# A change to a kernel

A Trainium2 kernel in raw Bass. Each change is traced through the code before it is run; then its result is given, and at the end why.

## The inputs

From the reference program:

~~~python
D_MODEL = 1024
BATCH = 1
SEQ = 1024
DEPTH = 1
GRID_W = 64
CTX_LEN = 256
H_A = 8
KV_A = 2
G_A = H_A // KV_A
DH_A = 64
WINDOW = 128
BLOCK = 128
BAND = BLOCK + 2 * WINDOW
H_B = 8
NOPE_B = 64
ROPE_B = 32
V_B = 64
Q_RANK = 384
KV_RANK = 256
MLA_SCALE = (NOPE_B + ROPE_B) ** -0.5
W_QA = H_A * DH_A
W_KA = KV_A * DH_A
W_VA = KV_A * DH_A
IN_WIDTHS = (W_QA, W_KA, W_VA, Q_RANK, KV_RANK, ROPE_B)
IN_DIM = sum(IN_WIDTHS)
SPLIT_POINTS = tuple(int(v) for v in np.cumsum(IN_WIDTHS)[:-1])
MIX_DIM = H_A * DH_A + H_B * V_B
N_EXPERTS = 16
CAP_FACTOR = 2
D_FF = 512
ROPE_BASE = 10000.0
EPS = 1e-6
CHUNK = 64
GDN_HEADS = 4
GDN_DK = 128
GDN_DV = 128
GDN_CONV = 4
ATT_HEADS = 8
ATT_DH = 64
ATT_BAND = 9
REL_CLIP = 128
D_FF_2 = 2816
FFN_CONV = 3
KEY_A = GDN_HEADS * GDN_DK
VAL_A = GDN_HEADS * GDN_DV
WIDTH_B = ATT_HEADS * ATT_DH
IN_SIZES = (KEY_A, KEY_A, VAL_A, VAL_A, GDN_HEADS, GDN_HEADS,
            WIDTH_B, WIDTH_B, WIDTH_B, D_MODEL, D_MODEL)
D_IN = sum(IN_SIZES)
def setup_inputs(seed=0):
    out = dict(first_inputs(seed))
    for name, value in second_inputs(seed + 1).items():
        if name != "x":
            out[name + "_2"] = value
    return out
def setup_inputs(seed=0):
    import zlib
    import numpy as np
    out = dict(_drawn_inputs(seed))
    spreads = {}
    factors = {'ctx': 2.696,
     'b_mod': 6.66,
     'norm_attn': 8.0,
     'norm_ffn': 6.896,
     'sink': 8.0,
     'q_norm': 8.0,
     'kv_norm': 8.0,
     'w_q_up': 2.856,
     'norm_mix_w_2': 4.714,
     'gdn_norm_w_2': 7.558,
     'norm_ffn_w_2': 13.36,
     'conv_ffn_b_2': 14.256,
     'norm_final_w_2': 7.48,
     'rel_bias_2': 3.419}
    for name, (base, spread) in spreads.items():
        noise = np.random.default_rng([zlib.crc32(name.encode()), seed]).standard_normal(out[name].shape)
        drawn = base * np.exp(spread * noise) if base else spread * noise
        out[name] = __import__('jax').numpy.asarray(drawn.astype(out[name].dtype))
    for name, factor in factors.items():
        out[name] = (out[name] * factor).astype(out[name].dtype)
    return out
~~~

## The kernel

This version passes the check below. Parts that the changes do not touch are left out, as marked.

~~~python
import numpy as np
import concourse.bass as bass
from concourse import mybir
F32 = mybir.dt.float32
BF16 = mybir.dt.bfloat16
U32 = mybir.dt.uint32
I32 = mybir.dt.int32
ALU = mybir.AluOpType
ACT = mybir.ActivationFunctionType
AX = mybir.AxisListType
P = 128
D = 1024
KD = D // P
SEQ, CTX = 1024, 256
NT, NC = SEQ // P, CTX // P
NK = NT + NC
BANK = 512
# ... lines 18 to 28 left out
GH, GDK = 4, 128
CHUNK = 64
# ... lines 31 to 36 left out
        self.eng, self.sem, self.n = eng, sem, 0
# ... lines 38 to 48 left out
        self.ps = nc.alloc_psum_tensor("banks", [P, 8 * BANK], F32)
# ... lines 50 to 52 left out
    def sem(self, name):
        self.mine.append(self.nc.alloc_semaphore(name))
        return self.mine[-1]
# ... lines 56 to 61 left out
    def area(self, name, at, *shape, dtype=F32, parts=P):
        n = int(np.prod(shape)) * (2 if dtype == BF16 else 4) // 4
        assert at + n <= self.words, (name, at, n, self.words)
        return self.nc.alloc_sbuf_tensor_at(name, [parts, *shape], dtype, offset=self.base + 4 * at)
    def bank(self, b, n=BANK):
        return self.ps[:, BANK * b:BANK * b + n]
# ... lines 68 to 102 left out
def mod_sums(nc, out, silu, w):
    for q in range(KD):
        last = nc.tensor.matmul(out[32 * (q % 4):32 * (q % 4) + 32, :], silu[:, q, :], w[:, q, :], start=q < 4, stop=q >= 4, skip_group_check=True)
    return last
def first_rows(c, k, d, x, ring, part):
    nc = c.nc
    cond_in, early_in, wm_in = c.sem("cond_in"), c.sem("constants_in"), [c.sem(f"wmod_in{i}") for i in range(4)]
    cleared, silu, sums, copied, columns, link, scales = (c.sem(f"mod_{s}") for s in ("cleared", "silu", "sums", "copied", "columns", "link", "scales"))
    squared, rooted, inverted, normed, turned, by_act, by_dve = (
        c.sem(f"rows_{s}") for s in ("squared", "rooted", "inverted", "normed", "turned", "by_act", "by_dve"))
# ... lines 113 to 119 left out
    with nc.Block(no_gpsimd_drain=True) as block:
# ... lines 121 to 183 left out
        def _(dve):
# ... lines 185 to 197 left out
            def turned_out(i):
                t0, n, q = groups[i]
# ... lines 200 to 212 left out
                turned_out(i)
# ... lines 214 to 227 stand in the diff
        @block.tensor
        def _(pe):
            def side_sums(s):
                pe.wait_ge(wm_in, 16 * (s - FIRST + 1))
                if s > FIRST:
                    pe.wait_ge(part_out, s - FIRST)
# ... lines 234 to 246 left out
            for t in range(NK):
# ... lines 248 to 253 left out
                for i, a, b in cuts:
                    if t == 0:
                        pe.wait_ge(k.w_in_in[i], 16)
                    for q in range(KD):
# ... lines 258 to 266 stand in the diff
            step = Chain(dve, turn)
# ... lines 268 to 279 left out
            def side_copy(s):
                dve.wait_ge(sums, s - FIRST + 1)
                if s > FIRST:
                    dve.wait_ge(picked, s - FIRST)
                nc.vector.tensor_copy(part[:, :], c.bank(3)).then_inc(part_out, 1)
            def side_mod(s):
                dve.wait_ge(picked, s - FIRST + 1)
                if s < 8:
# ... lines 288 to 294 stand in the diff
                    nc.vector.scalar_tensor_tensor(k.scale_f[:, :], k.mod[:, 24:32, 0], 1.0, k.norm_ffn[:, :], ALU.add, ALU.mult)
            dve.wait_ge(k.late_in, 16 * len(k.late_constants))
            for t in range(NK):
# ... lines 298 to 302 left out
                if t < NT:
                    rotate(k.qk_tok[:, t, 0:512], c.ps[:, (t % 2) * SET:(t % 2) * SET + 512], k.tmp[:, 0:512], k.rope_a[:, t], 8, 16).then_inc(vec, 1)
                    dve.wait_ge(copied, t + 1)
                    rotate(k.qk_tok[:, t, 512:640], raw[:, 0:128], k.tmp[:, 512:640], k.rope_a[:, t], 2, 16).then_inc(vec, 1)
                    rotate(kr, raw[:, 512:544], k.tmp[:, 640:672], k.rope_b[:, t], 1, 8).then_inc(vec, 1)
                else:
                    dve.wait_ge(copied, t + 1)
                    nc.vector.tensor_copy(k.qk_tok[:, t, 512:640], raw[:, 0:128]).then_inc(vec, 1)
# ... lines 311 to 319 stand in the diff
            n_sq = 0
# ... lines 321 to 347 left out
def project_up(c, k, d, which):
    nc = c.nc
    mm, act_done, vec, kr, link = (c.sem(f"up{which}_{s}") for s in ("product", "copied", "rotated", "shared", "link"))
# ... lines 351 to 416 left out
    scored, apart, negmax, exped, sunk, turned, out_act, out_dve, rowed, mixed, spread, scaled, link = (
        c.sem(f"{name}_{s}") for s in ("scored", "apart", "negmax", "exped", "sunk", "turned", "out_act", "out_dve", "rowed",
                                       "mixed", "spread", "scaled", "link"))
    prob, probT, col, wide, pre = bufs
# ... lines 421 to 434 left out
        at = SET * BANK * (u % 2) + e * second(u) + a
        return c.ps[:, at:at + m]
    def both(u):
        at = SET * BANK * (u % 2)
# ... lines 439 to 450 left out
        at = BANK * (TURN + use_of_product[v] % 2)
        return c.ps[:, at:at + P], c.ps[:, at + P:at + 2 * P]
    def turn_bank(g, m):
        at = BANK * (TURN + use_of_piece[g] % 2)
# ... lines 455 to 589 left out
def attend_latent(c, k, name, heads, bufs, before=None):
    nc = c.nc
    scored, negmax, exped, turned, out_act, out_dve, rowed, mixed, spread, scaled, link = (
        c.sem(f"{name}_{s}") for s in ("scored", "negmax", "exped", "turned", "out_act", "out_dve", "rowed", "mixed", "spread",
                                       "scaled", "link"))
    prob, probT, col, wide = bufs
# ... lines 596 to 600 left out
        at = W * (u % 2)
# ... lines 602 to 605 left out
        at = 7 * BANK
# ... lines 607 to 609 left out
        at = BANK * (TURN + (3 * u + i) % 2)
# ... lines 611 to 726 left out
    F = k.F
    x_all = c.area("x_all", F, NK, D)
    k.hT = c.area("hT", F + 10240, KD, SEQ)
    k.hcT = c.area("hcT", F + 18432, KD, CTX)
    k.w_in = [c.area(f"w_in{i}", F + 20480 + 4096 * i, KD, n) for i, n in enumerate((512, 512, W_IN - 1024))]
    k.junk = k.tmp
# ... lines 733 to 744 left out
    k.junk = c.area("junk_in", F + 44032, D)
# ... lines 746 to 753 left out
    for t0 in (0, 4):
# ... lines 755 to 818 left out
def mix_and_route(c, k, d):
    nc = c.nc
    product, gated, summed, squared, rooted, inverted, normed, turned, h_by_act, h_by_dve, logits = (
        c.sem(f"mix_{s}") for s in ("product", "gated", "summed", "squared", "rooted", "inverted", "normed", "turned", "h_by_act", "h_by_dve",
                                    "logits"))
    shifted, exped, soft, lists, ranked, listed, link = (
        c.sem(f"route_{s}") for s in ("shifted", "exped", "soft", "lists", "ranked", "listed", "link"))
    xn_out, y_out, router_in = [c.sem(f"xn_out{i}") for i in range(4)], c.sem("x1_out"), c.sem("router_in")
    x1, xn, h2T, junk, stat = k.x1, k.xn, k.h2T, k.junk, k.stat
# ... lines 828 to 833 stand in the diff
    with nc.Block(no_gpsimd_drain=True) as block:
        @block.sync
        def _(sp):
# ... lines 837 to 841 left out
            sp.dma_start(wg[0][:, :, :], d["w_gate"][0]).then_inc(k.wg_in[0], 16)
# ... lines 843 to 856 stand in the diff
            sp.dma_start(wd[2][:, :, :], d["w_down"][2]).then_inc(k.wd_in[2], 16)
# ... lines 858 to 860 left out
        def _(pe):
# ... lines 862 to 905 left out
            pe.wait_ge(soft, 2)
# ... lines 907 to 912 stand in the diff
                last.then_inc(listed, 1)
        @block.scalar
        def _(act):
# ... lines 916 to 932 left out
            for t in range(NT + 1):
# ... lines 934 to 937 left out
                if t < NT:
# ... lines 939 to 941 left out
                    nc.scalar.activation(junk[:, :], x1[:, t, :], ACT.Square, scale=D ** -0.5, accum_out=stat[:, 0, t:t + 1]).then_inc(squared, 1)
                    act.wait_ge(squared, t + 1)
# ... lines 944 to 946 left out
                if t == 7:
# ... lines 948 to 953 stand in the diff
# ... lines 954 to 1039 left out
    x, xT, act_out, h, hT, y = k.moe
    wg, wu, wd = k.expert_w
# ... lines 1042 to 1166 left out
    squared, weighed, weighed_sq, rooted, inverted, scaled, passed, rooted2, inverted2, normed, turned, by_act, by_dve = (
        c.sem(f"join_{s}") for s in ("squared", "weighed", "weighed_squared", "rooted", "inverted", "scaled", "passed", "rooted2", "inverted2",
                                     "normed", "turned", "by_act", "by_dve"))
# ... lines 1170 to 1268 left out
def first_experts(c, k, d):
    nc, F = c.nc, k.F
# ... lines 1271 to 1273 left out
    at = F + 23552
    k.route = (c.area("aff", at, 4, 32 + NE), c.area("affT", at + 192, BANK, parts=32 + NE), c.area("top_vals", at + 704, CAP, parts=32 + NE),
               c.area("top_idx", at + 832, CAP, dtype=U32, parts=32 + NE), c.area("top_idx_f", at + 960, CAP, parts=32 + NE),
# ... lines 1277 to 1283 stand in the diff
    k.y_dram = nc.dram_tensor("expert_sums", (SEQ, D), F32).ap()
    k.norm_rows_in = c.kept_sem("norm_rows_in")
    k.wg_in, k.wd_in = [c.sem(f"wg_in{i}") for i in range(3)], [c.sem(f"wd_in{i}") for i in range(3)]
# ... lines 1287 to 1303 left out
class Filler:
    def __init__(self, c, k, hT, ring, stage, qkT, d, last_kept):
        self.c, self.k, self.hT, self.ring, self.stage, self.qkT, self.d = c, k, hT, ring, stage, qkT, d
        self.kept = last_kept
        self.product, self.copied = c.sem("side_product"), c.sem("side_copied")
        self.w_in, self.stored = [c.sem(f"side_w_in{i}") for i in range(2)], [c.sem(f"side_stored{i}") for i in range(2)]
# ... lines 1310 to 1312 left out
        at = max(self.points.values(), default=0)
# ... lines 1314 to 1316 left out
    def multiply(self, pe, key):
        nc = self.c.nc
        while self.n < self.points[key]:
            f, half, q = self.n // 16, self.n // 8 % 2, self.n % 8
            u = self.n // 8
            if q == 0:
                if half == 0:
                    pe.wait_ge(self.w_in[f % 2], 16 * (f // 2 + 1))
                if u >= 2:
                    pe.wait_ge(self.copied, u - 1)
            last = nc.tensor.matmul(self.c.bank(6 + half), self.ring[:, f % 2, q, :], self.hT[:, q, BANK * half:BANK * half + BANK],
                                    start=q == 0, stop=q == 7)
            if q == 7:
                last.then_inc(self.product, 1)
            self.n += 1
# ... lines 1332 to 1352 left out
def delta_gate_rows(c, k, d, hT, w_z, w_ba, ba_rows, z, w_v, T, T3):
# ... lines 1354 to 1356 left out
    product, copied, weighed, stored = (c.sem(f"z_{s}") for s in ("product", "copied", "weighed", "stored"))
    with nc.Block(no_gpsimd_drain=True) as block:
# ... lines 1359 to 1399 left out
        def _(dve):
            nc.vector.tensor_tensor(T[:, 0, :, :], B12, B11, ALU.subtract).then_inc(rows_summed, 1)
            dve.wait_ge(rows_summed, 1)
            nc.vector.tensor_tensor(T[:, 1, :, :], B22, T[:, 0, :, :], ALU.subtract).then_inc(rows_summed, 1)
            nc.vector.tensor_tensor(T3[:, :, :], B22, B12, ALU.subtract).then_inc(rows_summed, 1)
            dve.wait_ge(rows_summed, 2)
            nc.vector.tensor_tensor(T[:, 2, :, :], T[:, 1, :, :], B21, ALU.subtract).then_inc(rows_summed, 1)
# ... lines 1407 to 1413 stand in the diff
        c.sem(f"feat_{s}") for s in ("product", "w_summed", "first_out", "corner_out", "combined", "tapped", "convolved", "ready", "squared",
                                     "summed"))
    K, N, H = 4, 6, BANK
    B11, B21, B22 = (hT[:, 4 * a:4 * a + 4, H * b:H * b + H] for a, b in ((0, 0), (1, 0), (1, 1)))
    T1, T2, T4 = (T[:, i, :, :] for i in range(3))
# ... lines 1419 to 1424 stand in the diff
        return S[f % 2][:, i, :, :]
# ... lines 1426 to 1433 left out
        at = (2 * f + g) * K + K - 1 - j
        return k.conv_taps[:, at:at + 1]
    with nc.Block(no_gpsimd_drain=True) as block:
# ... lines 1437 to 1442 left out
        def _(pool):
            def weight_sums(f):
# ... lines 1445 to 1452 left out
                nc.gpsimd.tensor_tensor(sum_of(f, 2), block_of(f, 0, 1), sum_of(f, 1), ALU.subtract).then_inc(w_summed, 1)
            weight_sums(0)
            weight_sums(1)
            for f in range(N):
                if f < 4:
                    for g in range(2 * f, 2 * f + 2):
# ... lines 1459 to 1465 stand in the diff
        @block.tensor
        def _(pe):
            for f in range(N):
                pe.wait_ge(w_in[f % 2], 16 * (f // 2 + 1))
# ... lines 1470 to 1509 left out
        def _(act):
            for f in range(N):
# ... lines 1512 to 1519 left out
                if 1 <= f < 5:
# ... lines 1521 to 1523 left out
                    nc.scalar.activation(rows[:, :], c.bank(7), ACT.Identity).then_inc(rows_out, 1)
                act.wait_ge(corner_out, f + 1)
                for g in range(2):
                    act.wait_ge(combined, 6 * f + 5 + g)
                    if f:
                        act.wait_ge(ready, 2 * f - 1 + g)
# ... lines 1530 to 1536 stand in the diff
                dve.wait_ge(tapped, 2 * f + g + 1)
# ... lines 1538 to 1542 left out
            for f in range(N):
# ... lines 1544 to 1558 left out
                taps(f, 0)
                dve.wait_ge(made, ready_product(f, 4))
# ... lines 1561 to 1567 stand in the diff
                                                                                          "scaled"))
    copied, turned, used, stored, link = (c.sem(f"tokens_{s}") for s in ("copied", "turned", "used", "stored", "link"))
    product = k.v_made
    G = k.gates
    T = NT * GH
# ... lines 1573 to 1578 stand in the diff
            for f in range(2):
                fill.load_weights(sp, f)
            for t in range(NT):
                sp.wait_ge(copied, t + 1)
# ... lines 1583 to 1585 left out
        def _(pe):
# ... lines 1587 to 1595 stand in the diff
                    pe.wait_ge(copied, t - 1)
# ... lines 1597 to 1639 left out
        def _(dve):
# ... lines 1641 to 1662 left out
            step(nc.vector.tensor_copy(k.chunk_decay[:, :, :], c.bank(7)[:, 2 * T:4 * T].rearrange("p (r n) -> p r n", r=2)))
            dve.sem_inc(exponents, 1)
            dve.wait_ge(scaled, 1)
            for t in range(NT):
                dve.wait_ge(turned, t + 1)
                for to, b, r in ((kd, 2, G_KD), (kbg, 2, G_KBG), (vb, 3, G_BETA)):
                    nc.vector.tensor_tensor(to[:, t], hd(c.bank(b + 2 * (t % 2))), col(r, t), ALU.mult).then_inc(used, 1)
def decay_rows(nc, k, step, gtri, gK, gQ, t):
    g = k.gates
    hd = lambda x: x.rearrange("p (h n) -> p h n", h=GH)
    wide = lambda x: x[:, :].unsqueeze(1).to_broadcast([P, GH, CHUNK])
    col = lambda r: g[:, r, GH * t:GH * t + GH].unsqueeze(2).to_broadcast([P, GH, CHUNK])
    step.put(nc.gpsimd.tensor_tensor(hd(gtri[:, :]), wide(k.tri_c), col(G_G), ALU.mult))
    step.put(nc.gpsimd.tensor_tensor(hd(gK[:, t % 2, :]), wide(k.ident_c), col(G_DK), ALU.mult))
# ... lines 1677 to 1683 stand in the diff
                                    "z", "sub", "final", "uv_out", "wt_out", "link"))
    gtri, gK, gQ, EK, EQ, LT, Lm, U, X, T = w
    LV, RING, C = 6, 4, CHUNK
    W = GH * C
    def bank(t, b, n=W):
        return c.bank(3 * (t % 2) + b, n)
    def hd(x):
        return x.rearrange("p (h n) -> p h n", h=GH)
    def own(x, h, r):
        return x[C * r:C * r + C, C * h:C * h + C]
# ... lines 1694 to 1698 left out
    for i in range(NT // 2):
        fill.plan([((i, "made"), 4), ((i, "paired"), 2), ((i, "one"), 1)])
        for l in range(1, LV):
            fill.plan([((i, l, "t1"), 1), ((i, l, "z"), 1)])
        fill.plan([((i, "fin"), 3)])
# ... lines 1704 to 1709 stand in the diff
        @block.gpsimd
# ... lines 1711 to 1734 left out
        def _(pe):
            for i, pair in enumerate(pairs):
                for t in pair:
# ... lines 1738 to 1744 left out
                    for h, r, rows in each_chunk():
                        tokens = slice(P * t + C * r, P * t + C * r + C)
                        last = nc.tensor.matmul(own(bank(t, 1), h, r), kT[:, h, tokens], kT[:, h, tokens], start=True, stop=True)
                    last.then_inc(made, 1)
                fill.multiply(pe, (i, "made"))
                for t in pair:
# ... lines 1751 to 1757 stand in the diff
                    pe.wait_ge(masked, masked_upto(t, 0))
# ... lines 1759 to 1786 left out
                for t in pair:
                    pe.wait_ge(sub, at_level(t, LV - 1) + 1)
                    for h, r, rows in each_chunk():
                        nc.tensor.matmul(bank(t, 1, BANK)[rows, P * h:P * h + P], own(U[:, t % 2, :], h, r), vb[rows, t, h, :], start=True, stop=True)
                    for r in range(2):
                        for h in range(GH):
                            rows = slice(C * r, C * r + C)
                            last = nc.tensor.matmul(bank(t, 2 * r)[:, C * h:C * h + C], kbg[rows, t, h, :], own(U[:, t % 2, :], h, r), start=True,
                                                    stop=True)
                    last.then_inc(fin, 1)
                fill.multiply(pe, (i, "fin"))
        @block.scalar
# ... lines 1799 to 1821 left out
        def _(dve):
            wide = k.ident_c[:, :].unsqueeze(1).to_broadcast([P, GH, C])
            for pair in pairs:
# ... lines 1825 to 1833 left out
                for t in pair:
                    dve.wait_ge(paired, t + 1)
                    dve.wait_ge(exps_q, t + 1)
                    nc.vector.tensor_tensor(PT[:, t], hd(bank(t, 2)), hd(EQ[:, t % 2, :]), ALU.mult).then_inc(placed, 1)
                for l in range(1, LV):
                    for t in pair:
                        dve.wait_ge(z, at_level(t, l) + 1)
                        if l < LV - 1:
                            nc.vector.tensor_tensor(X[:, t % 2, :], X[:, t % 2, :], bank(t, 2), ALU.subtract)
                        nc.vector.tensor_tensor(U[:, t % 2, :], U[:, t % 2, :], bank(t, 1), ALU.subtract).then_inc(sub, 1)
# ... lines 1844 to 1887 stand in the diff
        @block.gpsimd
        def _(pool):
            for n in range(N):
                t, r = n // 2, n % 2
                pool.wait_ge(st, n + 1)
                if n:
                    pool.wait_ge(ku, n)
                d = k.chunk_decay[:, r, GH * t:GH * t + GH].unsqueeze(2).to_broadcast([P, GH, P])
                nc.gpsimd.tensor_tensor(Sg[:, :].rearrange("p (h n) -> p h n", h=GH), S[:, :].rearrange("p (h n) -> p h n", h=GH), d,
                                        ALU.mult).then_inc(sg, 1)
        @block.vector
# ... lines 1899 to 1918 stand in the diff
    T = NT * GH
    fill.plan([(("gnorm", t), 4) for t in range(8)])
    with nc.Block(no_gpsimd_drain=True) as block:
# ... lines 1922 to 1930 left out
        def _(dve):
            step = Chain(dve, link)
            flat = lambda t: o[:, t].rearrange("p h n -> p (h n)")
# ... lines 1934 to 1937 left out
# ... lines 1938 to 1944 stand in the diff
# ... lines 1945 to 1956 left out
        def _(act):
            act.wait_ge(sums, 1)
            nc.scalar.activation(cols[:, 1, :], cols[:, 0, :], ACT.Sqrt, scale=1.0 / GDK, bias=k.eps[:, 0:1]).then_inc(rooted, 1)
# ... lines 1960 to 1966 stand in the diff
    s_in = [c.sem(f"branch_s_in{i}") for i in range(2)]
    made, rows_summed, w_summed, first_out, corner_out, combined, opened, scaled, mixed = (
        c.sem(f"branch_{s}") for s in ("product", "rows_summed", "w_summed", "first_out", "corner_out", "combined", "opened", "scaled", "mixed"))
    w_o_in, row_in = [c.sem(f"w_out_2_in{i}") for i in range(2)], c.sem("norm_row_in")
    product_o, summed, squared, rooted, inverted, normed, turned, by_act, by_dve, stored = (
        c.sem(f"x3_{s}") for s in ("product", "summed", "squared", "rooted", "inverted", "normed", "turned", "by_act", "by_dve", "stored"))
    H = BANK
# ... lines 1974 to 2005 left out
    def ready(g, m):
# ... lines 2007 to 2217 left out
    w_in = k.ffn_in
    made, rows_summed, w_summed, first_out, corner_out, combined, tapped, conv, silu, done = (
        c.sem(f"ffn_{s}") for s in ("product", "rows_summed", "w_summed", "first_out", "corner_out", "combined", "tapped", "convolved",
                                    "silu", "done"))
    H = BANK
    flat = lambda x: x.rearrange("p q n -> p (q n)")
# ... lines 2224 to 2347 left out
def ffn_down(c, k, d, actT, w, sums, x, stat, junk, out):
    nc = c.nc
    RING, N, H = 8, NF2 // 2, BANK
    w_in = k.down_in
    used, a_summed, b_summed, made, added, squared, meaned, rooted, inverted, scaled, stored = (
        c.sem(f"down_{s}") for s in ("used", "a_summed", "b_summed", "product", "added", "squared", "mean", "root", "inverse", "scaled",
                                     "stored"))
# ... lines 2355 to 2498 left out
def second_block(c, k, d, out):
    nc = c.nc
    at = [k.F2]
# ... lines 2502 to 2519 left out
    k.gates, k.chunk_decay = put("gates", 16, NT * GH), put("chunk_decay", 2, NT * GH)
    k.ba, k.cols = put("ba", NT, 2 * GH), put("cols", 2, NT * GH)
    k.second_in, k.n_second = c.sem("second_in"), len(loads)
    A = at[0]
    assert A <= k.F
    k.x_dram = nc.dram_tensor("x_rows", (SEQ, D), F32).ap()
    k.z_dram = nc.dram_tensor("z_rows", (NT, P, GH, GDK), F32).ap()
    k.v_dram = nc.dram_tensor("v_rows", (NT, P, BANK), F32).ap()
    k.qk_dram = nc.dram_tensor("qk_rows", (8, P, SEQ), F32).ap()
    k.w_z_in, k.w_v_in, k.z_in, k.v_made = c.sem("w_z_in"), c.sem("w_v_in"), c.sem("z_in"), c.sem("v_made")
    hT = c.area("hT2", A, KD, SEQ)
    M = A + 8192
    g4 = lambda t: list(range(t, t + 4))
    top = c.words - NT * D
    ring = [c.area(f"feat_ring{i}", M + 12288 + 2048 * i, 2 * KD, P) for i in range(2)]
    ring_in = [c.sem(f"feat_ring_in{i}") for i in range(2)]
    w_z, w_ba = c.area("w_z", M + 18496, KD, 512), c.area("w_ba", M + 22592, KD, 32)
    between_blocks(c, k, d, loads, c.area("x2", top, NT, D), c.area("x2_weighed", top - NT * D, NT, D),
                   c.area("junk2", M + 16384, 2, D), c.area("join_stat", M + 18432, 7, NT), hT, w_z, w_ba, ring, ring_in)
# ... lines 2539 to 2546 stand in the diff
    side = M + 36864
    qkT = c.area("band_qkT", M, 8, SEQ)
# ... lines 2549 to 2565 stand in the diff
    h_in = [c.sem("band_v_in"), c.kept_sem("bias_in")]
# ... lines 2567 to 2600 left out
    ring = [c.area("ffn_ring0", M + 16384, 2 * KD, P), c.area("ffn_ring1", M + 4096, 2 * KD, P)]
# ... lines 2602 to 2608 left out
    acc, u = c.area("ffn_acc", M, 2, SEQ), c.area("ffn_u", M + 2048, 2, SEQ)
# ... lines 2610 to 2655 left out
def constants(c, k, d):
    at = [0]
# ... lines 2658 to 2667 left out
        return t
# ... lines 2669 to 2674 stand in the diff
    k.gate_a_at = at[0]
    k.gate_a, k.gate_f = loaded("gate_a", D, late=True), loaded("gate_f", D, late=True)
    k.cond = put("cond", KD, 2)
    k.silu_rows_at = at[0]
    k.silu_rows = put("spare_rows", KD, P)
    k.silu_c = c.area("silu_c", k.silu_rows_at, KD, 32)
    k.pick, k.pick_all = c.area("pick", k.silu_rows_at + 256, 2), c.area("pick_all", k.silu_rows_at + 264, P)
# ... lines 2682 to 2685 left out
    k.F = at[0]
# ... lines 2687 to 2700 left out
def rope_tables(dim, heads_first=False):
# ... lines 2702 to 2769 left out
~~~

## The check

Each version is built for the chip and then run in the instruction-level simulator with its race detector on. The run must end, and the outputs must be finite and agree with the reference within bounds. A version can fail by a data race, a semaphore race, a deadlock, NaN or inf, wrong values, a read of memory that it has not written, or a refusal by the build. The simulator fills memory that was never written with NaN and refuses most reads of bytes that still belong to an earlier tile.

## Change 1, to the kernel above

~~~diff
--- before.py
+++ after.py
@@ -214,14 +214,14 @@
 def project_in(c, k, d, slab, part):
     nc = c.nc
     wm_in, sums, part_out, picked, mod_done = (c.sem(f"side_mod_{s}") for s in ("w_in", "sums", "copied", "picked", "done"))
-    FIRST = 4
+    FIRST, LAST_SLAB = 4, 10
     mm, vec, copied, sq, scaled, sd, rs, link, turn = (c.sem(f"in_{s}") for s in
                                                        ("product", "rotated", "copied", "squares", "scaled", "root", "recip", "banks", "link"))
     SET = 4 * BANK
     with nc.Block(no_gpsimd_drain=True) as block:
         @block.sync
         def _(sp):
-            for s in range(FIRST, 12):
+            for s in range(FIRST, LAST_SLAB):
                 if s > FIRST:
                     sp.wait_ge(sums, s - FIRST)
                 sp.dma_start(slab[:, :, :], d["w_mod"][s]).then_inc(wm_in, 16)
@@ -258,9 +258,9 @@
                         last = nc.tensor.matmul(c.ps[:, base + a:base + b], h[:, q, :], k.w_in[i][:, q, 0:b - a],
                                                 start=q == 0, stop=q == KD - 1)
                 last.then_inc(mm, 1)
-                if t >= 1 and t - 1 + FIRST < 12:
+                if t >= 1 and t - 1 + FIRST < LAST_SLAB:
                     side_pick(t - 1 + FIRST)
-                if t + FIRST < 12:
+                if t + FIRST < LAST_SLAB:
                     side_sums(t + FIRST)
         @block.vector
         def _(dve):
@@ -288,7 +288,7 @@
                     nc.vector.tensor_tensor(k.mod[:, 4 * s:4 * s + 4, :], c.bank(7)[:, 0:8].rearrange("p (m s) -> p m s", s=2),
                                             k.b_mod[:, 4 * s:4 * s + 4].unsqueeze(2).to_broadcast([P, 4, 2]), ALU.add).then_inc(mod_done, 1)
                 else:
-                    to = (k.gate_a, k.gate_f)[(s - 8) // 2][:, BANK * (s % 2):BANK * (s % 2) + BANK]
+                    to = k.gate_a[:, BANK * (s % 2):BANK * (s % 2) + BANK]
                     nc.vector.tensor_tensor(to, c.bank(7), to, ALU.add).then_inc(mod_done, 1)
                 if s == 8:
                     dve.wait_ge(mod_done, s - FIRST)
@@ -311,9 +311,9 @@
                     nc.vector.tensor_copy(kr, raw[:, 512:544]).then_inc(vec, 2)
                 dve.wait_ge(sd, t + 1)
                 nc.vector.reciprocal(k.lstat[:, 2, t, 0:2 if t < NT else 1], k.lstat[:, 1, t, 0:2 if t < NT else 1]).then_inc(rs, 1)
-                if t >= 1 and t - 1 + FIRST < 12:
+                if t >= 1 and t - 1 + FIRST < LAST_SLAB:
                     side_mod(t - 1 + FIRST)
-                if t + FIRST < 12:
+                if t + FIRST < LAST_SLAB:
                     side_copy(t + FIRST)
         @block.scalar
         def _(act):
@@ -828,6 +828,7 @@
     aff, affT, vals, idxs, idxf, rev, cols, sel = k.route
     wg, wu, wd = k.expert_w
     rated, rows_out = c.sem("route_rated"), c.sem("route_rows_out")
+    slab_in, slab_summed, slab_out, gate_made, gate_out = (c.sem(f"gate_f_{s}") for s in ("slab_in", "summed", "copied", "made", "out"))
     NR = CAP // 8
     def rated_rows(t):
         return c.bank(7 - t // 4)[:, BANK // 2 + P * (t % 2):BANK // 2 + P * (t % 2) + P]
@@ -843,14 +844,18 @@
             sp.dma_start(wu[0][:, :, :], d["w_up"][0]).then_inc(k.wg_in[0], 16)
             sp.dma_start(wd[0][:, :, :], d["w_down"][0]).then_inc(k.wd_in[0], 16)
             sp.wait_ge(product, NT)
-            sp.dma_start(wd[1][:, :, :], d["w_down"][1]).then_inc(k.wd_in[1], 16)
+            sp.dma_start(k.gate_slab[0][:, :, :], d["w_mod"][10]).then_inc(slab_in, 16)
             for t in range(NT):
                 sp.wait_ge(normed, t + 1)
                 sp.dma_start(k.xn_dram[P * t:P * t + P, :], xn[:, t % 4, :]).then_inc(xn_out[t % 4], 16)
                 sp.dma_start(k.y_dram[P * t:P * t + P, :], x1[:, t, :]).then_inc(y_out, 16)
             sp.wait_ge(product, 2 * NT)
+            sp.dma_start(k.gate_slab[1][:, :, :], d["w_mod"][11]).then_inc(slab_in, 16)
             sp.dma_start(wg[1][:, :, :], d["w_gate"][1]).then_inc(k.wg_in[1], 16)
             sp.dma_start(wu[1][:, :, :], d["w_up"][1]).then_inc(k.wg_in[1], 16)
+            sp.wait_ge(slab_summed, 1)
+            sp.dma_start(wd[1][:, :, :], d["w_down"][1]).then_inc(k.wd_in[1], 16)
+            sp.wait_ge(slab_summed, 2)
             sp.wait_ge(y_out, 16 * NT)
             sp.dma_start(wg[2][:, :, :], d["w_gate"][2]).then_inc(k.wg_in[2], 16)
             sp.dma_start(wu[2][:, :, :], d["w_up"][2]).then_inc(k.wg_in[2], 16)
@@ -907,6 +912,15 @@
             for j in range(4):
                 last = nc.tensor.transpose(c.ps[0:32 + NE, 6 * BANK + P * j:6 * BANK + P * j + P], aff[:, j, :], k.ident[:, :])
             last.then_inc(lists, 1)
+            for i in range(2):
+                pe.wait_ge(slab_in, 16 * (i + 1))
+                if i == 0:
+                    pe.wait_ge(summed, 2 * NT)
+                mod_sums(nc, c.bank(i), k.silu_c, k.gate_slab[i]).then_inc(slab_summed, 1)
+            for i in range(2):
+                pe.wait_ge(slab_out, i + 1)
+                nc.tensor.matmul(c.bank(2 + i), k.ident[:, :], k.gate_f[:, BANK * i:BANK * i + BANK], start=True, stop=False)
+                nc.tensor.matmul(c.bank(2 + i), k.pick_all[:, :], k.gate_part[i][:, :], start=False, stop=True).then_inc(gate_made, 1)
             pe.wait_ge(ranked, 1)
             for i, (at, src) in enumerate(((0, vals), (0, idxf), (32, rev[0]), (32, rev[1]))):
                 last = nc.tensor.transpose(c.bank(i // 2)[:, NE * (i % 2):NE * (i % 2) + NE], src[at:at + NE, :], k.ident[at:at + NE, at:at + NE])
@@ -948,6 +962,12 @@
                     nc.scalar.activation(cols[:, 2, 0:1], k.eps[:, 0:1], ACT.Exp)
             routed_out(NT - 1)
             exponents(1)
+            for i in range(2):
+                act.wait_ge(slab_summed, i + 1)
+                nc.scalar.activation(k.gate_part[i][:, :], c.bank(i), ACT.Identity).then_inc(slab_out, 1)
+            for i in range(2):
+                act.wait_ge(gate_made, i + 1)
+                nc.scalar.activation(k.gate_f[:, BANK * i:BANK * i + BANK], c.bank(2 + i), ACT.Identity).then_inc(gate_out, 1)
         @block.vector
         def _(dve):
             step = Chain(dve, link)
@@ -1277,7 +1297,9 @@
                [c.area(f"turned_back{i}", at + 1088 + 128 * i, CAP, parts=32 + NE) for i in range(2)], c.area("route_cols", at + 1344, 3, NT),
                c.area("pairs", at + 1368, 6, NE))
     k.w_router, k.rated, k.pick16 = c.area("w_router", at + 1464, KD, 32), c.area("rated_rows", at + 1720, 2, P), c.area("pick16", at + 1976, NE)
-    k.junk = k.silu_rows[:, :, :].rearrange("p q n -> p (q n)")
+    k.junk = c.area("route_junk", k.rope_at, D)
+    k.gate_slab, k.gate_part = [c.area(f"gate_slab{i}", F + a, KD, BANK) for i, a in enumerate((1024, 5120))], [c.area("gate_part0", k.silu_rows_at + 392, BANK),
+                                                                                                         c.area("gate_part1", k.rope_at + D, BANK)]
     k.valT = c.area("valT", F + 37888, NE)
     k.idxT = c.area("idxT", F + 37904, NE, dtype=U32)
     k.xn_dram = nc.dram_tensor("xn_rows", (SEQ, D), F32).ap()
@@ -1407,7 +1429,7 @@
             for t in range(NT):
                 dve.wait_ge(copied, t + 1)
                 nc.vector.tensor_tensor(z[:, t], z[:, t], k.gdn_norm[:, :].unsqueeze(1).to_broadcast([P, GH, P]), ALU.mult).then_inc(weighed, 1)
-def delta_features(c, k, d, hT, w, w_in, feat, acc, u, sq, T, T3, S, part, rows, w_v):
+def delta_features(c, k, d, hT, w, w_in, qv, kT, v_tile, acc, u, sq, T, T3, S, part, rows, w_v):
     nc = c.nc
     rows_out, picked = c.sem("feat_rows_out"), c.sem("feat_picked")
     made, w_summed, first_out, corner_out, combined, tapped, conv, ready, squared, summed = (
@@ -1419,6 +1441,17 @@
     BANK_OF = {1: 0, 6: 1, 7: 2, 2: 0, 5: 3, 3: 4, 4: 5}
     FREED = (None, 1, 2, 4, 5, 6)
     ORDER = (1, 6, 7, 2, 5, 3, 4)
+    def by_tile(x, t0=0):
+        return x.rearrange("p (t n) -> p t n", n=P)[:, t0:, :]
+    def feature(g):
+        if g < GH:
+            return qv[:, g, :, 1:3, :].rearrange("p t r n -> p t (r n)")
+        if g < 2 * GH:
+            return by_tile(kT[:, g - GH, :])
+        h, t0 = g - 2 * GH, int(g == 2 * GH)
+        flat, at = qv[:, :, :, :, :].rearrange("p h t r n -> p (h t r n)"), 2 * P * (NT * h + t0) - CHUNK
+        last = 2 * P * (NT * h + NT - 1) + CHUNK
+        return flat[:, at:last + P].rearrange("p (t n) -> p t n", n=2 * P)[:, :, 0:P]
     def block_of(f, g, kh):
         return w[f % 2][:, KD * g + 4 * kh:KD * g + 4 * kh + 4, :]
     def sum_of(f, i):
@@ -1459,7 +1492,7 @@
                         pool.wait_ge(ready, g + 1)
                         if f:
                             pool.wait_ge(summed, f)
-                        nc.gpsimd.tensor_tensor(sq[:, g % 2, :], feat[:, g, :], feat[:, g, :], ALU.mult).then_inc(squared, 1)
+                        nc.gpsimd.tensor_tensor(by_tile(sq[:, g % 2, :]), feature(g), feature(g), ALU.mult).then_inc(squared, 1)
                 if f + 2 < N:
                     weight_sums(f + 2)
             pool.wait_ge(squared, 8)
@@ -1530,7 +1563,9 @@
                     nc.scalar.activation(acc[:, g, :], u[:, g, :], ACT.Identity, scale=tap(f, g, 0)).then_inc(tapped, 1)
                 for g in range(2):
                     act.wait_ge(conv, (K - 1) * (2 * f + g + 1))
-                    nc.scalar.activation(feat[:, 2 * f + g, :], acc[:, g, :], ACT.Silu).then_inc(ready, 1)
+                    if 2 * f + g == 2 * GH:
+                        nc.scalar.activation(v_tile[:, :], acc[:, g, 0:P], ACT.Silu)
+                    nc.scalar.activation(feature(2 * f + g), by_tile(acc[:, g, :], int(2 * f + g == 2 * GH)), ACT.Silu).then_inc(ready, 1)
         @block.vector
         def _(dve):
             def taps(f, g):
@@ -1561,7 +1596,7 @@
                 nc.vector.tensor_tensor(lower[0], lower[0], product(f, 4), ALU.subtract).then_inc(combined, 1)
                 taps(f, 1)
 (G_G, G_BIAS, G_DK, G_DQ, G_KD, G_KBG, G_Q, G_BETA, G_IN, G_MAX, G_MIN, G_LOG) = (0, 1, 2, 3, 4, 5, 6, 7, 8, 10, 12, 14)
-def delta_tokens(c, k, d, hT, w_v, v, feat, kd, kbg, vb, rows, fill):
+def delta_tokens(c, k, d, hT, w_v, v, qv, kT, v_tile, kd, kbg, vb, rows, fill):
     nc = c.nc
     rows_link = c.sem("first_rows_link")
     linear, exped, logged, gated, sums, exponents, scaled = (c.sem(f"gates_{s}") for s in ("linear", "exp", "log", "gate", "sums", "exponents",
@@ -1573,6 +1608,7 @@
     by_token = lambda x: x.rearrange("p (t h) -> p t h", h=GH)
     col = lambda r, t: G[:, r, GH * t:GH * t + GH].unsqueeze(2).to_broadcast([P, GH, P])
     hd = lambda x: x.rearrange("p (h n) -> p h n", h=GH)
+    flat = qv[:, :, :, :, :].rearrange("p h t r n -> p (h t r n)")
     with nc.Block(no_gpsimd_drain=True) as block:
         @block.sync
         def _(sp):
@@ -1587,9 +1623,12 @@
             def turn(t):
                 if t >= 2:
                     pe.wait_ge(used, 3 * (t - 1))
-                for b, f in ((2, 4), (3, 8)):
-                    for h in range(GH):
-                        last = nc.tensor.transpose(c.bank(b + 2 * (t % 2))[:, P * h:P * h + P], feat[:, f + h, P * t:P * t + P], k.ident[:, :])
+                for h in range(GH):
+                    nc.tensor.transpose(c.bank(2 + 2 * (t % 2))[:, P * h:P * h + P], kT[:, h, P * t:P * t + P], k.ident[:, :])
+                for h in range(GH):
+                    i = 2 * P * (NT * h + t) - CHUNK
+                    x = flat[:, i:i + P] if i > 0 else v_tile[:, :]
+                    last = nc.tensor.transpose(c.bank(3 + 2 * (t % 2))[:, P * h:P * h + P], x, k.ident[:, :])
                 last.then_inc(turned, 1)
             for t in range(NT):
                 if t >= 2:
@@ -1677,7 +1716,7 @@
     step(nc.gpsimd.tensor_tensor(hd(gQ[:, t % 2, :]), wide(k.ident_c), col(G_DQ), ALU.mult))
     step.put(nc.gpsimd.tensor_tensor(gK[:, t % 2, :], gK[:, t % 2, :], gtri[:, :], ALU.add))
     step(nc.gpsimd.tensor_tensor(gQ[:, t % 2, :], gQ[:, t % 2, :], gtri[:, :], ALU.add))
-def delta_inverse(c, k, qT, kT, kbg, vb, PT, w, fill):
+def delta_inverse(c, k, qv, kT, kbg, vb, PT, w, fill, gates_turned):
     nc = c.nc
     spread, made, exps, exps_q, paired, at, placed, masked, one, base, t1, t1_out, z, sub, fin, uv_out, wt_out, link = (
         c.sem(f"inv_{s}") for s in ("spread", "made", "decay", "decay_q", "paired", "rows", "placed", "masked", "first", "base", "t1", "t1_out",
@@ -1704,6 +1743,8 @@
     with nc.Block(no_gpsimd_drain=True) as block:
         @block.sync
         def _(sp):
+            for r in range(2):
+                sp.dma_start(k.gates[C * r:C * r + C, G_IN, :], k.gates[C - C * r:2 * C - C * r, G_Q, :]).then_inc(gates_turned, 16)
             for f in range(5):
                 fill.load_weights(sp, f + 2)
                 fill.store(sp, f)
@@ -1751,7 +1792,7 @@
                     pe.wait_ge(exps_q, t + 1)
                     for h, r, rows in each_chunk():
                         tokens = slice(P * t + C * r, P * t + C * r + C)
-                        last = nc.tensor.matmul(own(bank(t, 2), h, r), kT[:, h, tokens], qT[:, h, tokens], start=True, stop=True)
+                        last = nc.tensor.matmul(own(bank(t, 2), h, r), kT[:, h, tokens], qv[:, h, t, 1 + r, :], start=True, stop=True)
                     last.then_inc(paired, 1)
                 fill.multiply(pe, (i, "paired"))
                 for t in pair:
@@ -1844,44 +1885,41 @@
                 for t in pair:
                     dve.wait_ge(fin, t + 1)
                     for r in range(2):
-                        last = nc.vector.tensor_copy(kbg[:, t, :, C * r:C * r + C], hd(bank(t, 2 * r)))
+                        last = nc.vector.tensor_copy(qv[:, :, t, 3 * r, :], hd(bank(t, 2 * r)))
                     last.then_inc(wt_out, 1)
-def delta_scan(c, k, qT, kd, PT, UV, WT, S, Sg, Us, o, tq, z, fill):
+def delta_scan(c, k, qv, kd, PT, UV, S, Sg, Us, o, tq, z, fill, gates_turned):
     nc = c.nc
-    ws, us, ku, st, sg, ot, link, qs = (c.sem(f"scan_{s}") for s in ("ws", "u", "ku", "state", "decayed", "out", "link", "qs"))
+    wq, us, ku, st, sg, ot, link = (c.sem(f"scan_{s}") for s in ("wq", "u", "ku", "state", "decayed", "out", "link"))
     N = SEQ // CHUNK
     fill.plan([(("scan", n), 1) for n in range(N)])
     with nc.Block(no_gpsimd_drain=True) as block:
         @block.sync
         def _(sp):
             for t in range(NT):
-                sp.dma_start(z[:, t], k.z_dram[t]).then_inc(k.z_in, 16)
+                for r in range(2):
+                    sp.dma_start(z[CHUNK * r:CHUNK * r + CHUNK, t], k.z_dram[t, CHUNK - CHUNK * r:2 * CHUNK - CHUNK * r]).then_inc(k.z_in, 16)
             fill.load_weights(sp, 7)
             fill.store(sp, 5)
         @block.tensor
         def _(pe):
             for n in range(N):
                 t, r = n // 2, n % 2
-                rows = slice(CHUNK * r, CHUNK * r + CHUNK)
+                rows, turned = slice(CHUNK * r, CHUNK * r + CHUNK), slice(CHUNK - CHUNK * r, 2 * CHUNK - CHUNK * r)
                 pe.wait_ge(st, n + 1)
+                if n >= 2:
+                    pe.wait_ge(ot, 2 * (n - 1))
                 for h in range(GH):
-                    last = nc.tensor.matmul(c.ps[rows, P * h:P * h + P], WT[:, t, h, rows], S[:, P * h:P * h + P], start=True, stop=True)
-                last.then_inc(ws, 1)
-                if n:
-                    pe.wait_ge(ot, 2 * n)
-                for h in range(GH):
-                    last = nc.tensor.matmul(c.ps[rows, BANK + P * h:BANK + P * h + P], qT[:, h, CHUNK * n:CHUNK * n + CHUNK],
-                                            S[:, P * h:P * h + P], start=True, stop=True)
-                last.then_inc(qs, 1)
+                    last = nc.tensor.matmul(c.bank(n % 2)[:, P * h:P * h + P], qv[:, h, t, 2 * r:2 * r + 2, :].rearrange("p a n -> p (a n)"), S[:, P * h:P * h + P], start=True, stop=True)
+                last.then_inc(wq, 1)
+                fill.multiply(pe, ("scan", n))
                 pe.wait_ge(us, n + 1)
                 for h in range(GH):
                     last = nc.tensor.matmul(c.bank(2)[:, P * h:P * h + P], kd[rows, t, h, :], Us[rows, P * h:P * h + P], start=True, stop=True)
                 last.then_inc(ku, 1)
                 for h in range(GH):
-                    last = nc.tensor.matmul(c.ps[rows, 3 * BANK + P * h:3 * BANK + P * h + P], PT[rows, t, h, :],
+                    last = nc.tensor.matmul(c.ps[turned, 3 * BANK + P * h:3 * BANK + P * h + P], PT[rows, t, h, :],
                                             Us[rows, P * h:P * h + P], start=True, stop=True)
                 last.then_inc(link, 1)
-                fill.multiply(pe, ("scan", n))
         @block.scalar
         def _(act):
             fill.copy_out(act, ("scan", N - 1))
@@ -1899,20 +1937,20 @@
         def _(dve):
             hd = lambda x: x.rearrange("p (h n) -> p h n", h=GH)
             nc.vector.memset(S[:, :], 0.0).then_inc(st, 1)
+            dve.wait_ge(gates_turned, 32)
             for n in range(N):
                 t, r = n // 2, n % 2
-                rows = slice(CHUNK * r, CHUNK * r + CHUNK)
-                dve.wait_ge(ws, n + 1)
-                nc.vector.tensor_tensor(hd(Us[rows, :]), UV[rows, t], hd(c.ps[rows, 0:BANK]), ALU.subtract).then_inc(us, 1)
-                dve.wait_ge(qs, n + 1)
-                g = k.gates[rows, G_Q, GH * t:GH * t + GH].unsqueeze(2).to_broadcast([CHUNK, GH, P])
-                nc.vector.tensor_tensor(hd(tq[rows, :]), hd(c.ps[rows, BANK:2 * BANK]), g, ALU.mult).then_inc(ot, 1)
+                rows, turned = slice(CHUNK * r, CHUNK * r + CHUNK), slice(CHUNK - CHUNK * r, 2 * CHUNK - CHUNK * r)
+                dve.wait_ge(wq, n + 1)
+                nc.vector.tensor_tensor(hd(Us[rows, :]), UV[rows, t], hd(c.bank(n % 2)[rows, :]), ALU.subtract).then_inc(us, 1)
+                g = k.gates[turned, G_IN, GH * t:GH * t + GH].unsqueeze(2).to_broadcast([CHUNK, GH, P])
+                nc.vector.tensor_tensor(hd(tq[turned, :]), hd(c.bank(n % 2)[turned, :]), g, ALU.mult).then_inc(ot, 1)
                 dve.wait_ge(sg, n + 1)
                 dve.wait_ge(ku, n + 1)
                 nc.vector.tensor_tensor(S[:, :], Sg[:, :], c.bank(2), ALU.add).then_inc(st, 1)
                 dve.wait_ge(link, n + 1)
                 dve.wait_ge(ot, 2 * n + 1)
-                nc.vector.tensor_tensor(o[rows, t], hd(tq[rows, :]), hd(c.ps[rows, 3 * BANK:4 * BANK]), ALU.add).then_inc(ot, 1)
+                nc.vector.tensor_tensor(o[turned, t], hd(tq[turned, :]), hd(c.ps[turned, 3 * BANK:4 * BANK]), ALU.add).then_inc(ot, 1)
 def gated_norm(c, k, o, z, tmp, cols, oaT, loads, fill):
     nc = c.nc
     sums, rooted, link, made, turned, out = (c.sem(f"gnorm_{s}") for s in ("sums", "root", "link", "made", "turned", "out"))
@@ -1938,7 +1976,7 @@
             dve.sem_inc(sums, 1)
             dve.wait_ge(rooted, 1)
             step(nc.vector.reciprocal(cols[:, 0, :], cols[:, 1, :]))
-            dve.wait_ge(k.z_in, 16 * NT)
+            dve.wait_ge(k.z_in, 32 * NT)
             for t in range(NT):
                 step(nc.vector.tensor_tensor(o[:, t], o[:, t], cols[:, 0, GH * t:GH * t + GH].unsqueeze(2).to_broadcast([P, GH, P]), ALU.mult))
                 nc.vector.tensor_tensor(o[:, t], o[:, t], z[:, t], ALU.mult).then_inc(made, 1)
@@ -1960,7 +1998,11 @@
             fill.copy_out(act, ("gnorm", 7))
             for t in range(NT):
                 act.wait_ge(turned, t + 1)
-                nc.scalar.activation(oaT[:, :, P * t:P * t + P], c.bank(t % 4).rearrange("p (h n) -> p h n", h=GH), ACT.Identity).then_inc(out, 1)
+                for r in range(2):
+                    at = P * t + CHUNK - CHUNK * r
+                    last = nc.scalar.activation(oaT[:, :, at:at + CHUNK], c.bank(t % 4).rearrange("p (h r n) -> p h r n", h=GH, r=2)[:, :, r],
+                                                ACT.Identity)
+                last.then_inc(out, 1)
 def mix_branches(c, k, d, hT, aT, bT, big, small, S, T, Ta, Tb, part, pr, sig, w_o, x, slot, xn, norm_row, stat, junk, hT3, ffn_w0):
     nc = c.nc
     G, N = 8, 16
@@ -2539,8 +2581,9 @@
     w_v = c.area("w_v", M + 28736, KD, 512)
     T, T3 = c.area("feat_rows", M + 32832, 3, 4, BANK), c.area("feat_rows3", M + 16384, 4, BANK)
     delta_gate_rows(c, k, d, hT, w_z, w_ba, c.area("ba_rows", M + 22848, 2, BANK), c.area("z_rows", M + 24640, NT, GH, GDK), w_v, T, T3)
-    feat = c.area("featT", M, 12, SEQ)
-    delta_features(c, k, d, hT, ring, ring_in, feat, c.area("feat_acc", M + 20480, 2, SEQ), c.area("feat_u", M + 22528, 2, SEQ),
+    qv, kT = c.area("q_and_v", M, GH, NT, 4, CHUNK), c.area("kT", M + 8192, GH, SEQ)
+    v_tile = c.area("v_first", M + 39936, P)
+    delta_features(c, k, d, hT, ring, ring_in, qv, kT, v_tile, c.area("feat_acc", M + 20480, 2, SEQ), c.area("feat_u", M + 22528, 2, SEQ),
                    c.area("feat_squares", M + 18432, 2, SEQ), T, T3,
                    [c.area(f"feat_w_sums{i}", M + 25088 + 1536 * i, 3, 4, P) for i in range(2)], c.area("feat_part", M + 24576, BANK),
                    c.area("square_rows", M + 28160, BANK), w_v)
@@ -2549,17 +2592,18 @@
     fill = Filler(c, k, hT, c.area("side_ring", side, 2, KD, P), [c.area("side_stage", side + 2048, SEQ), k.tmp], qkT, d, 6)
     kd, vb, kbg = (c.area(n, M + 12288 + 4096 * i, NT, GH, GDK) for i, n in enumerate(("k_tok", "v_tok", "kb_tok")))
     H = GH * CHUNK
+    gates_turned = c.sem("gates_turned")
     rows = (c.area("inv_gtri", M + 34816, H), c.area("inv_gK", M + 35072, 2, H), c.area("inv_gQ", M + 35584, 2, H))
-    delta_tokens(c, k, d, hT, w_v, c.area("v_rows", M + 24576, NT, BANK), feat, kd, kbg, vb, rows, fill)
+    delta_tokens(c, k, d, hT, w_v, c.area("v_rows", M + 24576, NT, BANK), qv, kT, v_tile, kd, kbg, vb, rows, fill)
     PT = c.area("PT", M + 24576, NT, GH, CHUNK)
     B, W = M + 8192, M + 28672
-    w = (*rows, c.area("inv_EK", B + 2048, 2, H),
+    w = (*rows, c.area("inv_EK", side + 3584, 2, H),
          c.area("inv_EQ", side + 3072, 2, H), c.area("inv_LT", W, 2, H),
          c.area("inv_Lm", W + 4096, 2, 4, H), c.area("inv_U", W + 1024, 2, H), c.area("inv_X", W + 2048, 2, H), c.area("inv_T", W + 3072, 2, H))
-    delta_inverse(c, k, feat[:, 0:4, :], feat[:, 4:8, :], kbg, vb, PT, w, fill)
+    delta_inverse(c, k, qv, kT, kbg, vb, PT, w, fill, gates_turned)
     o, z = c.area("delta_out", W + 4096, NT, GH, P), c.area("z_again", W, NT, GH, GDK)
-    delta_scan(c, k, feat[:, 0:4, :], kd, PT, vb, kbg, c.area("state", B, BANK), c.area("state_decayed", B + 512, BANK),
-               c.area("scan_u", B + 1024, BANK), o, c.area("scan_q", B + 1536, BANK), z, fill)
+    delta_scan(c, k, qv, kd, PT, vb, c.area("state", B, BANK), c.area("state_decayed", B + 512, BANK),
+               c.area("scan_u", B + 1024, BANK), o, c.area("scan_q", B + 1536, BANK), z, fill, gates_turned)
     k.oaT = c.area("oaT", c.words - 4096, 4, SEQ)
     v = c.area("band_v", M + 12288, NT, 512)
     bias = c.area("band_bias", M + 16384, HS, 5 * P)
@@ -2669,6 +2713,7 @@
     k.ident, k.ident_bf = loaded("ident", P), loaded("ident_bf", P, dtype=BF16, late=True)
     k.F2 = at[0]
     k.mask_prev, k.mask_next = loaded("mask_prev", P, dtype=BF16, late=True), loaded("mask_next", P, dtype=BF16, late=True)
+    k.rope_at = at[0]
     k.rope_a, k.rope_b = loaded("rope_a", NT, 2, DA, late=True), loaded("rope_b", NT, 2, ROPE, late=True)
     k.b_mod, k.norm_attn, k.norm_ffn = loaded("b_mod", 32), loaded("norm_attn", KD), loaded("norm_ffn", KD)
     k.q_norm, k.kv_norm, k.sink = loaded("q_norm", KQ, late=True), loaded("kv_norm", KKV, late=True), loaded("sink", HA, late=True)
~~~

### Trace

1. Hunks in order.
 - `project_in`: slabs 4..9 instead of 4..11, and the last branch writes `gate_a` only.
 - `mix_and_route`: new semaphores `slab_in`, `slab_summed`, `slab_out`, `gate_made`, `gate_out`. `sync` loads `w_mod[10]` and `w_mod[11]` into two slabs and moves the `wd[1]` load. PE, ACT and banks 0..3 finish `gate_f`.
 - `first_experts`: `junk` moves to `rope_at`; `gate_slab` and `gate_part` are new areas.
 - `delta_features`: `feat` becomes `qv`, `kT`, `v_tile`.
 - `delta_tokens`: transposes read the new layout.
 - `delta_inverse`: a gates DMA is added, and W^T is copied into `qv` slots 0 and 3.
 - `delta_scan`: W and q share one matmul, and output halves are swapped.
 - `gated_norm`: `z_in` reaches 32·NT, and halves are swapped back into `oaT`.
 - `second_block`: new areas, with EK moved. `constants`: `rope_at`.

2. `project_in` loops. With FIRST 4 and LAST_SLAB 10, t=0..5 sum slabs 4..9, and t=1..6 pick slabs 4..9. `sync` issues six loads, each after the previous slab's sums. `s` 8 and 9 write `gate_a` halves 0 and 512. PE, DVE and `sync` bounds agree, and `wm_in` always has one load in flight per wait. This closes.

3. Areas of the gate work. `silu_c` takes 8·32=256 words, `pick` starts at 256, and `pick_all` runs 264..392. `gate_part0` runs 392..904, inside the 1024-word spare area. Since `junk` left that area, the printed `junk` writes no longer overwrite `silu_c` or `pick_all`. `junk` takes 1024 words at `rope_at` and `gate_part1` the next 512. The rope tables hold 16·DA + 16·ROPE words; DA's value is left out, though 64 and 32 would give exactly 1536. The rope readers printed are in `project_in`, earlier. The slabs take F+1024..5120 and F+5120..9216; the neighbours there are left out.

4. Does `gate_f` get the right sum? `mod_sums` fills four 32-row strips of a bank, q and q+4 accumulating per strip. ACT copies the bank to `gate_part[i]` after `slab_summed` i+1. PE waits `slab_out` i+1, then adds identity times `gate_f` and `pick_all` times the part. ACT writes `gate_f` only after `gate_made` i+1. Operands are legal: PE writes PSUM, ACT reads it. The later transposes into banks 0 and 1 follow `slab_out` 2. Who last used banks 1..3 is in left-out lines; `summed` 2·NT is the printed guard.

5. Can the new waits cycle? `sync` waits `slab_summed` 1 before `wd[1]`, and 2 before `wg[2]`. PE reaches the slabs after `soft` 2, and `soft` needs no printed load issued after those waits. Both slab loads are issued before the first of these waits. No cycle appears.

6. What does `pe.wait_ge(slab_in, 16 * (i + 1))` prove at i=0? Both loads increment one semaphore: `sp.dma_start(k.gate_slab[0]...).then_inc(slab_in, 16)` after `product` NT=8, and `sp.dma_start(k.gate_slab[1]...).then_inc(slab_in, 16)` after `product` 16. Between them `sync` waits only `normed` 1..8 and `product` 16. None of those is raised by the first load, nor by anything printed that read its slab. PE itself reads slab 0 only after `lists`, later than `product` 16. So the printed lines show no event proving that the first landed before the second load is issued.

7. Values for step 6. A full load adds 16, in sixteen separate increments by engines that finish independently. If nothing orders the two, load 0 at 12 and load 1 at 4 make 16, and PE reads slab 0 with engines still outstanding. The Trainium skill's DMA page says exactly this: two DMAs in flight on one semaphore can satisfy the lower wait through the later one's early completions, and issue order on one queue is no completion order. The long time between the issues makes that unlikely, but nothing printed orders it. If nothing left out orders the loads either, the wait for 16 can be met by different increments: a semaphore race. The wait for 32 at i=1 is sound, being the total.

8. Other shared DMA counts. `gates_turned` gets two loads and is waited on at 32 only. `z_in` gets 16 loads and is waited on at 32·8=256, the total. Neither has an intermediate wait printed, so these hold.

9. Layout of v in `qv`. A head has 8·256=2048 words. For h=0, t0=1: at=192, last=1856, end 1984, giving seven rows of 256. For h=3: at=6080, end 8128, giving eight rows, below 8192. `turn` reads 256·(8h+t)-64, the same addresses; h=0, t=0 reads `v_tile`. `v_tile` is written by ACT before the `ready` increment of g=8, and read in the following block. EQ starts at side+3072 = M+39936, the same place as `v_tile`, but its writer comes in `delta_inverse`, after the transposes. EK goes to M+40448.

10. Does the filler overwrite live `qv` through `qkT` at M? Units: each pair plans 4+2+1+10+3=20, so 80 in the inverse, 16 in the scan and 32 in the norm. At 16 per feature, 0..4 fall in the inverse, 5 in the scan, 6 and 7 in the norm. The `last_kept` value is 6, and 0..5 are the stored ones in the printed calls; 6 and 7 come after the scan, when `qv` is dead. The copy's own lines are left out.

11. Scan. r=0 takes slots 0,1 (W, q): W·S in rows 0..63, q·S in 64..127. r=1 takes slots 2,3 (q, W): W in 64..127, q in 0..63. This matches `rows` and `turned`. At n=2 PE waits `ot` 2, after trip 0's reads of bank 0; at n=15 it waits 28, trip 13's end. Bank 3 halves are in different quadrants. The `o` rows are swapped, z is loaded swapped, gates swapped into G_IN, and `oaT` columns are swapped back. Us is rewritten after `link` of the earlier trip. This closes.

12. The one likely fault is the lower `slab_in` wait, with two loads for which no order is printed. If the loads are unordered, it is structural and independent of timing, so a race detector should report it ahead of any value error. Left-out neighbours of the slabs and banks are the residual doubt. The forecast is a semaphore race.

Verdict before the run: it fails with a semaphore race (chance of passing: 24 in 100).

### Result

The version passed the check.

## Why change 1 passed

A near version was refused by the build:

~~~text
AssertionError: matmul: the stationary operand (lhsT) lowers to [[8192, 128], [4096, 2], [1, 64]], which must be a [K, M] pattern with exactly one free dimension (got 3 dims including the partition dim); slice or rearrange lhsT so its free dims merge (the compiler back end: "RHS AP can only have one free dimension")
  line 2729, in program: second_block(c, k, d, out)
  line 2590, in second_block: delta_scan(c, k, c.area("w0_q0", M, 2, 4096), c.area("q1_w1", M + 4096, 2, 16384), kd, PT, vb, c.area("state", B, BANK), c.area("state_decayed", B + 512, BANK),
  line 1886, in delta_scan: @block.tensor
[cut]
~~~

From that version to this one (the hunks that bear on the fault; 11 others are left out):

~~~diff
--- before.py
+++ after.py
@@ -1869,7 +1885,8 @@
                 for t in pair:
                     dve.wait_ge(fin, t + 1)
-                    nc.vector.tensor_copy(kT[:, :, P * t:P * t + C], hd(bank(t, 0)))
-                    nc.vector.tensor_copy(kbg[:, :, t, C:2 * C], hd(bank(t, 2))).then_inc(wt_out, 1)
-def delta_scan(c, k, w0_q0, q1_w1, kd, PT, UV, S, Sg, Us, o, tq, z, fill, gates_turned):
+                    for r in range(2):
+                        last = nc.vector.tensor_copy(qv[:, :, t, 3 * r, :], hd(bank(t, 2 * r)))
+                    last.then_inc(wt_out, 1)
+def delta_scan(c, k, qv, kd, PT, UV, S, Sg, Us, o, tq, z, fill, gates_turned):
     nc = c.nc
     wq, us, ku, st, sg, ot, link = (c.sem(f"scan_{s}") for s in ("wq", "u", "ku", "state", "decayed", "out", "link"))
@@ -1893,7 +1910,5 @@
                     pe.wait_ge(ot, 2 * (n - 1))
                 for h in range(GH):
-                    at = SEQ * h + CHUNK * n
-                    both = (w0_q0, q1_w1)[r][:, :, at:at + CHUNK]
-                    last = nc.tensor.matmul(c.bank(n % 2)[:, P * h:P * h + P], both, S[:, P * h:P * h + P], start=True, stop=True)
+                    last = nc.tensor.matmul(c.bank(n % 2)[:, P * h:P * h + P], qv[:, h, t, 2 * r:2 * r + 2, :].rearrange("p a n -> p (a n)"), S[:, P * h:P * h + P], start=True, stop=True)
                 last.then_inc(wq, 1)
                 fill.multiply(pe, ("scan", n))
@@ -2567,6 +2582,7 @@
     T, T3 = c.area("feat_rows", M + 32832, 3, 4, BANK), c.area("feat_rows3", M + 16384, 4, BANK)
     delta_gate_rows(c, k, d, hT, w_z, w_ba, c.area("ba_rows", M + 22848, 2, BANK), c.area("z_rows", M + 24640, NT, GH, GDK), w_v, T, T3)
-    feat = c.area("featT", M, 12, SEQ)
-    delta_features(c, k, d, hT, ring, ring_in, feat, c.area("feat_acc", M + 20480, 2, SEQ), c.area("feat_u", M + 22528, 2, SEQ),
+    qv, kT = c.area("q_and_v", M, GH, NT, 4, CHUNK), c.area("kT", M + 8192, GH, SEQ)
+    v_tile = c.area("v_first", M + 39936, P)
+    delta_features(c, k, d, hT, ring, ring_in, qv, kT, v_tile, c.area("feat_acc", M + 20480, 2, SEQ), c.area("feat_u", M + 22528, 2, SEQ),
                    c.area("feat_squares", M + 18432, 2, SEQ), T, T3,
                    [c.area(f"feat_w_sums{i}", M + 25088 + 1536 * i, 3, 4, P) for i in range(2)], c.area("feat_part", M + 24576, BANK),
@@ -2575,18 +2591,17 @@
     qkT = c.area("band_qkT", M, 8, SEQ)
     fill = Filler(c, k, hT, c.area("side_ring", side, 2, KD, P), [c.area("side_stage", side + 2048, SEQ), k.tmp], qkT, d, 6)
-    kd, vb = (c.area(n, M + 12288 + 4096 * i, NT, GH, GDK) for i, n in enumerate(("k_tok", "v_tok")))
-    kbg = c.area("kb_tok", M + 20480, GH, NT, GDK)
+    kd, vb, kbg = (c.area(n, M + 12288 + 4096 * i, NT, GH, GDK) for i, n in enumerate(("k_tok", "v_tok", "kb_tok")))
+    H = GH * CHUNK
     gates_turned = c.sem("gates_turned")
-    H = GH * CHUNK
     rows = (c.area("inv_gtri", M + 34816, H), c.area("inv_gK", M + 35072, 2, H), c.area("inv_gQ", M + 35584, 2, H))
-    delta_tokens(c, k, d, hT, w_v, c.area("v_rows", M + 24576, NT, BANK), feat, kd, kbg, vb, rows, fill)
+    delta_tokens(c, k, d, hT, w_v, c.area("v_rows", M + 24576, NT, BANK), qv, kT, v_tile, kd, kbg, vb, rows, fill)
     PT = c.area("PT", M + 24576, NT, GH, CHUNK)
     B, W = M + 8192, M + 28672
-    w = (*rows, c.area("inv_EK", B + 2048, 2, H),
+    w = (*rows, c.area("inv_EK", side + 3584, 2, H),
          c.area("inv_EQ", side + 3072, 2, H), c.area("inv_LT", W, 2, H),
          c.area("inv_Lm", W + 4096, 2, 4, H), c.area("inv_U", W + 1024, 2, H), c.area("inv_X", W + 2048, 2, H), c.area("inv_T", W + 3072, 2, H))
-    delta_inverse(c, k, feat[:, 4:8, :], feat[:, 0:4, :], kbg, vb, PT, w, fill, gates_turned)
+    delta_inverse(c, k, qv, kT, kbg, vb, PT, w, fill, gates_turned)
     o, z = c.area("delta_out", W + 4096, NT, GH, P), c.area("z_again", W, NT, GH, GDK)
-    delta_scan(c, k, c.area("w0_q0", M, 2, 4096), c.area("q1_w1", M + 4096, 2, 16384), kd, PT, vb, c.area("state", B, BANK), c.area("state_decayed", B + 512, BANK),
+    delta_scan(c, k, qv, kd, PT, vb, c.area("state", B, BANK), c.area("state_decayed", B + 512, BANK),
                c.area("scan_u", B + 1024, BANK), o, c.area("scan_q", B + 1536, BANK), z, fill, gates_turned)
     k.oaT = c.area("oaT", c.words - 4096, 4, SEQ)
~~~

The scan joins W and q of a chunk in one stationary operand. The message states the rule: lhsT must be "a [K, M] pattern with exactly one free dimension". In the near version `both = (w0_q0, q1_w1)[r][:, :, at:at + CHUNK]` took two runs of 64 words, 4096 apart for r=0, giving `[[8192, 128], [4096, 2], [1, 64]]`, and the build refused it.

Here `qv` is `[P, GH, NT, 4, CHUNK]`, and `qv[:, h, t, 2 * r:2 * r + 2, :].rearrange("p a n -> p (a n)")` covers two adjacent 64-word slots: 128 contiguous words, one free dimension.

For that, slots 0 and 3 must take W while v also lies there. The words v uses, from `i = 2 * P * (NT * h + t) - CHUNK`, span slot 3 of one tile and slot 0 of the next. `delta_tokens` transposes v in its own block, before `delta_inverse` runs `nc.vector.tensor_copy(qv[:, :, t, 3 * r, :], ...)`; `v_tile` holds the piece that would start at -64. EK had to leave `B + 2048`, which is M+10240 and now inside the live `kT` (M+8192 to M+12288); it sits at `side + 3584`.

The trace in hindsight. Step 7 turned a hazard it called unlikely into the verdict, and step 12 assumed "a race detector should report it". The Trainium skill does say that two DMAs in flight can together meet the lower wait on one semaphore. Nothing printed says that the checker rejects it on every schedule.

The printed code does show eight `normed` waits and the wait for `product` 16 between the two 2 MiB loads. So load 0 had likely landed in the simulated run; the pass does not show why the checker accepted it. The passing version still has this sharing, and whether it ever goes wrong on a chip is not run.

Step 11 placed the slots correctly but never tested `qv[:, h, t, 2 * r:2 * r + 2, :].rearrange("p a n -> p (a n)")` as a stationary operand; the slot strides would have shown it merges. No step said why EK moved off `kT`. The recounted sums (80 units, `ot` 28, 256 for `z_in`) hold.

To carry over. When two matmuls are merged by joining their stationary operands, check from the strides that the joined columns form one free dimension, then check what else lived in the slots that adjacency requires. A shared DMA semaphore with an intermediate wait is a chip hazard to note where two of its DMAs can be in flight together.
